# A change to a kernel

A Trainium2 kernel in raw Bass for eight cores. Each change is traced through the code before it is run; then its result is given, and at the end why.

## The inputs

From the reference program:

~~~python
D_MODEL = 1024
BATCH = 8
SEQ = 2048
DEPTH = 1
DEC_BATCH = 16
DEC_SEQ = 16
PAST_LEN = 2048
CHUNK = 64
RET_HEADS = 4
RET_DK = 128
RET_DV = 128
RET_THETA = 10000.0
RET_W = RET_HEADS * RET_DV
SWA_HEADS = 8
SWA_KV_HEADS = 2
SWA_HD = 64
SWA_REP = SWA_HEADS // SWA_KV_HEADS
SWA_WINDOW = 128
SWA_NB = SWA_WINDOW // CHUNK
SWA_ROT_DIM = SWA_HD // 4
SWA_THETA = 500000.0
SWA_W = SWA_HEADS * SWA_HD
MIX_W = RET_W + SWA_W
D_FF = 4 * D_MODEL
PROJ_SPLITS = (RET_HEADS * RET_DK, RET_HEADS * RET_DK, RET_W, RET_W, SWA_W, SWA_KV_HEADS * SWA_HD, SWA_KV_HEADS * SWA_HD)
PROJ_OFFSETS = tuple(int(o) for o in np.cumsum(PROJ_SPLITS)[:-1])
PROJ_W = int(sum(PROJ_SPLITS))
ALPHA = (2.0 * DEPTH) ** 0.25
BETA = (8.0 * DEPTH) ** -0.25
LN_EPS = 1e-5
GN_EPS = 1e-5
NEG_INF = -1e30
def setup_inputs(seed: int = 0) -> dict:
    key = jax.random.key(seed)
    ks = jax.random.split(key, 16)
    win = min(SWA_WINDOW, PAST_LEN)
    f32 = jnp.float32
    return {
        "x_prompt": jax.random.normal(ks[0], (BATCH, SEQ, D_MODEL), f32),
        "x_sample": jax.random.normal(ks[1], (DEC_BATCH, DEC_SEQ, D_MODEL), f32),
        "cache_swa_k": jax.random.normal(ks[2], (DEPTH, DEC_BATCH, win, SWA_KV_HEADS, SWA_HD), f32),
        "cache_swa_v": jax.random.normal(ks[3], (DEPTH, DEC_BATCH, win, SWA_KV_HEADS, SWA_HD), f32),
        "state_ret": 0.5 * jax.random.normal(ks[4], (DEPTH, DEC_BATCH, RET_HEADS, RET_DK, RET_DV), f32),
        "w_in": jax.random.normal(ks[5], (DEPTH, D_MODEL, PROJ_W), f32) * D_MODEL ** -0.5,
        "ret_gn_w": 1.0 + 0.02 * jax.random.normal(ks[6], (DEPTH, RET_W), f32),
        "swa_sinks": 0.5 * jax.random.normal(ks[7], (DEPTH, SWA_HEADS), f32),
        "w_out": jax.random.normal(ks[8], (DEPTH, MIX_W, D_MODEL), f32) * (MIX_W ** -0.5) * BETA,
        "ln1_w": 1.0 + 0.02 * jax.random.normal(ks[9], (DEPTH, D_MODEL), f32),
        "ln1_b": 0.02 * jax.random.normal(ks[10], (DEPTH, D_MODEL), f32),
        "w_up": jax.random.normal(ks[11], (DEPTH, D_MODEL, D_FF), f32) * D_MODEL ** -0.5,
        "w_down": jax.random.normal(ks[12], (DEPTH, D_FF, D_MODEL), f32) * (D_FF ** -0.5) * BETA,
        "ln2_w": 1.0 + 0.02 * jax.random.normal(ks[13], (DEPTH, D_MODEL), f32),
        "ln2_b": 0.02 * jax.random.normal(ks[14], (DEPTH, D_MODEL), f32),
    }
~~~

## The kernel

This version passes the check below. Parts that the changes do not touch are left out, as marked.

~~~python
import contextlib
import numpy as np
import concourse.bass as bass
import concourse.mybir as mybir
from concourse.bass_utils import run_bass_kernel_spmd
F32 = mybir.dt.float32
BF16 = mybir.dt.bfloat16
AF = mybir.ActivationFunctionType
ALU = mybir.AluOpType
AX = mybir.AxisListType
D = 1024
SEQ = 2048
NTP = 16
NT = 17
# ... lines 15 to 73 left out
NS = NT
def tile_of(s):
    return NTP if s == 0 else s - 1
def rows_of(t):
    return 64 if t == NTP else 128
def chunk_index(s, cc):
    return 0 if s == 0 else 2 * s - 1 + cc
def chunks_of(s):
    return (0,) if s == 0 else (0, 1)
def key_chunks(s, cc):
# ... lines 84 to 91 stand in the diff
DN0 = [0]
# ... lines 93 to 101 stand in the diff
def y_index(t, u=None):
    return [x for v in range(15, 20) for x in parts(v)].index(t)
def build_nc():
    nc = bass.Bass("TRN2", target_bir_lowering=False)
    def din(name, shape):
        return nc.dram_tensor(name, list(shape), F32, kind="ExternalInput").ap()
    def dout(name, shape):
        return nc.dram_tensor(name, list(shape), F32, kind="ExternalOutput").ap()
    xp = din("xp", [SEQ, D])
# ... lines 111 to 129 left out
    y_p = dout("y_p", [SEQ, D])
    y_s = dout("y_s", [2, 16, D])
# ... lines 132 to 138 left out
    with es:
        def sem(name):
            return es.enter_context(nc.semaphore(name))
# ... lines 142 to 148 left out
        WB = sb("WB", [128, 8192], BF16)
        Wo = WB[:, :].rearrange("p (k e) -> p k e", k=8)
        yacc = sb("yacc", [128, NT, D], F32)
        lnw_b = sb("lnw_b", [128, D], F32)
        lnb_b = sb("lnb_b", [128, D], F32)
# ... lines 154 to 158 left out
        lmv4 = sb("lmv4", [128, 4, 2], F32)
# ... lines 160 to 164 left out
        PB = [es.enter_context(nc.psum_tensor("pb%d" % i, [128, 512], F32)) for i in range(8)]
# ... lines 166 to 175 left out
        xb = [sb1("xb%d" % i, [128, D], BF16) for i in range(2)]
# ... lines 177 to 195 left out
        S = sb1("S", [128, 4, 128], F32)
# ... lines 197 to 201 left out
        on = sb1("on", [128, 512], F32)
# ... lines 203 to 230 left out
        x1T += [sb("x1T%d" % b, [128, 8, BCOL[b]], BF16) for b in range(2, 5)]
# ... lines 232 to 234 left out
        lrs4 = sb("lrs4", [128, 4], F32)
        mrs4 = sb("mrs4", [128, 4], F32)
        nmr4 = sb("nmr4", [128, 4], F32)
        d_ctab, d_cms, d_id, d_gn, d_ln1, d_ln2, d_sink, d_xc = (sem(n) for n in ("d_ctab", "d_cms", "d_id", "d_gn", "d_ln1", "d_ln2", "d_sink", "d_xc"))
        d_win = {n: sem("d_win_" + n) for n in GROUPS}
# ... lines 240 to 247 stand in the diff
        d_wdn = [[sem("d_wdn%d_%d" % (i, k)) for k in range(4)] for i in range(2)]
        d_x1T = pair("d_x1T")
        (g_xs0, g_init, g_sink, g_q, g_k, g_S, g_lve, g_lrs0, g_lrs, g_lnw, g_x1, g_ts, g_gve, g_grs, g_mix, g_qtm0, g_qtm, g_kS,
         g_os, g_hT, g_e1, g_e2, g_e3, g_rs2, g_w2) = (sem(n) for n in (
             "g_xs0", "g_init", "g_sink", "g_q", "g_k", "g_S", "g_lve", "g_lrs0", "g_lrs", "g_lnw", "g_x1", "g_ts", "g_gve", "g_grs",
# ... lines 253 to 260 stand in the diff
             "v_rq", "v_rk", "v_sr", "v_sq", "v_sk", "v_skf", "v_mx", "v_nm", "v_den", "v_rden", "v_pvn", "v_tr", "v_mask", "v_S", "v_gst",
             "v_gmv", "v_gate", "v_gn", "v_oadd", "v_lst", "v_lmv", "v_lst2", "v_st2", "v_w2", "v_yadd", "v_y"))
        s_ph2 = sem("s_ph2")
        BANK = {"sq": 0, "skv": 1, "q": 2, "k": 0, "v": 1, "g": 2}
# ... lines 265 to 270 stand in the diff
        def n_qkT(s):
            return 16 * (s // 2) if s % 2 == 0 else 16 * (s // 2 + 1)
        def n_PT(s, cc):
            return 16 * (s + 1 if cc == 0 else s)
        def wup(bi, i):
            if bi == 0:
                p = WA[:, i * 2048:(i + 1) * 2048]
            elif i < 3:
                p = WA[:, 16384 + i * 2048:16384 + (i + 1) * 2048]
            else:
                p = wsp[:, :]
            return p.rearrange("p (k e) -> p k e", k=8)
        def wdn(bi, fc):
# ... lines 284 to 289 stand in the diff
            return 4 + n % 4
        def rows_y(t):
            return slice(64, 96) if t == NTP else slice(0, 128)
        def tensor_program(pe):
            def proj(s, name):
# ... lines 295 to 298 left out
                for kc in range(8):
                    ins = pe.matmul(PB[BANK[name]][0:R, 0:c1 - c0], lhsT=xT[s % 2][:, kc, 0:R], rhs=w_in_sb(name)[:, kc, :],
                                    start=(kc == 0), stop=(kc == 7))
# ... lines 302 to 315 stand in the diff
            def proj_q(s):
                if s >= 1:
                    pe.wait_ge(v_gate, s)
# ... lines 319 to 328 left out
            def ret_scores(s):
                R, p = rows_of(tile_of(s)), s % 2
                if s == 0:
                    pe.wait_ge(v_tr, TR["qk"])
                else:
# ... lines 334 to 339 stand in the diff
                ins.then_inc(p_sc, 1)
            def ret_outputs(s):
                R, p = rows_of(tile_of(s)), s % 2
                pe.wait_ge(v_mask, s + 1)
                pe.wait_ge(a_v, s + 1)
                if s == NS - 1:
                    pe.wait_ge(v_gn, s)
                elif s >= 1:
                    pe.wait_ge(v_pvn, s)
                if s == 0:
                    pe.wait_ge(a_Sb, 2)
                    pe.wait_ge(g_qtm, 2)
                elif s >= 2:
                    pe.wait_ge(a_Sb, s + 1)
# ... lines 354 to 363 left out
                for b, (r0, r1) in enumerate(spans):
                    if b == 1:
                        pe.wait_ge(v_S, 1)
# ... lines 367 to 370 left out
            def swa_scores(s, cc):
                p, ci = s % 2, chunk_index(s, cc)
                pe.wait_ge(d_sq[p], 48 * (s // 2 + 1))
                if ci >= 1:
                    pe.wait_ge(a_ex, ci)
# ... lines 376 to 398 left out
            def swa_values(s):
                if s == 0:
                    pe.wait_ge(d_cv, 64)
                for cc in chunks_of(s):
                    if s == NS - 1:
                        pe.wait_ge(v_tr, TR["P%d" % cc])
                    else:
                        pe.wait_ge(d_PT[cc], n_PT(s, cc))
                pe.wait_ge(a_V, s + 1)
# ... lines 408 to 419 left out
                for cc in range(2):
                    nk = key_chunks(s, cc)
                    c = 2 * (s - 1) + cc
                    for hf in range(2):
                        sl = (hf * 2 + cc) * 65
                        for k in range(nk):
                            for g in range(2):
                                gs = slice(64 * g, 64 * g + 64)
                                ins = pe.matmul(PB[B_PV[g]][:, sl:sl + 65], lhsT=PT[cc][gs, k * 2 + hf, :],
                                                rhs=Vr[gs, (c - nk + 1 + k) % 8, 0:65], start=(k == 0), stop=(k == nk - 1))
                ins.then_inc(p_pv, 1)
            def out_proj(s):
                R, p = rows_of(tile_of(s)), s % 2
                if s < NS - 1:
                    pe.wait_ge(d_mr[p], 16 * (s // 2 + 1))
                else:
                    pe.wait_ge(v_tr, TR["mix"])
                if s == 0:
                    pe.wait_ge(a_wo, 8)
                    pe.wait_ge(g_os, 1)
                elif s >= NS - 2:
                    pe.wait_ge(v_tr, TR["o%d" % s])
# ... lines 442 to 452 stand in the diff
                            lhsT = mixT[p][:, kc, 0:R]
                        elif s == 0:
                            lhsT = swaT[0][:, (kc - 4) * 64:(kc - 3) * 64]
# ... lines 456 to 462 stand in the diff
                for j in range(nb):
                    ins = pe.transpose(PBb[bank][:, j * R:(j + 1) * R], src[0:R, j * 128:(j + 1) * 128], ident[0:R, 0:R])
                ins.then_inc(p_tr, 1)
            def qk_first():
                pe.wait_ge(d_id, 16)
                pe.wait_ge(g_k, 1)
                transposes(B_SC, qk_tm[0], 64, 8)
            def P_last(cc):
                pe.wait_ge(a_ex, chunk_index(NS - 1, 1) + 1)
# ... lines 472 to 487 left out
            def mlp_up(u, fcs=range(8)):
                grp, b = u // 5, u % 5
                bi, use, ncol = grp % 2, 16 * (grp // 2 + 1), BCOL[b]
                if u == 0 and fcs[0] == 0:
                    pe.wait_ge(v_gate, NS)
                    pe.wait_ge(v_S, n_kv(NS - 1))
                if grp == 0 and fcs[0] == 0:
                    last = X1_ORDER.index(BLK[b][-1])
                    for n in (last - 1, last):
                        pe.wait_ge(d_x1T[n % 2], n_x(n))
                for fc in fcs:
                    n = 8 * u + fc
                    if n >= 2:
                        pe.wait_ge(a_hr, n - 1)
# ... lines 502 to 564 left out
        def scalar_program(act):
            def sq_copy(s):
# ... lines 567 to 570 left out
                act.copy(sqk_tm[0:R, 0:512].rearrange("p (r g d) -> p g r d", r=4, g=2),
                         PB[BANK["sq"]][0:R, :].rearrange("p (g r d) -> p g r d", g=2, r=4)).then_inc(a_sq, 1)
            def skv_copies(s):
# ... lines 574 to 586 left out
                ins.then_inc(a_V, 1)
                if s in (0, NS - 1):
                    if s:
                        act.wait_ge(d_x1T[0], n_x(6))
                    act.copy(skf[0:R, :], bank[0:R, 0:128]).then_inc(a_kvf, 1)
                    act.copy(svf[0:R, :], bank[0:R, 128:256]).then_inc(a_kvf, 1)
            def exps(s, cc):
                ci = chunk_index(s, cc)
                act.wait_ge(v_nm, ci + 1)
                if n_PT(s, cc) > 16:
                    act.wait_ge(d_PT[cc], n_PT(s, cc) - 16)
                if s == 0:
                    act.wait_ge(g_init, 1)
                    Pv = P[0][:, 0:384].rearrange("p (k g j) -> p k g j", k=3, g=2)
                    for g in range(2):
                        bank = PB[B_SWA[g]]
# ... lines 603 to 605 left out
                    ins.then_inc(a_ex, 1)
# ... lines 607 to 609 left out
                for g in range(2):
                    for hf in range(2):
                        o = cc * 4 + g * 2 + hf
                        ins = act.activation(Pv[:, 0:nk, hf, g, :],
# ... lines 614 to 619 stand in the diff
                act.activation(sexp[s % 2][:, 0:w], ts[:, 0:w], AF.Exp).then_inc(a_sexp, 1)
            def v_decay(s):
                R = rows_of(tile_of(s))
# ... lines 623 to 626 left out
                for h in range(4):
                    ins = act.activation(v2[s % 2][0:R, h * 128:(h + 1) * 128], PB[BANK["v"]][0:R, h * 128:(h + 1) * 128],
                                         AF.Copy, scale=dv[:, h:h + 1])
                ins.then_inc(a_v, 1)
            def gate_tanh(s):
# ... lines 632 to 635 left out
                act.activation(gw[s % 2][0:R, :], PB[BANK["g"]][0:R, :], AF.Tanh, scale=0.5).then_inc(a_th, 1)
            def state_cast(s):
                if s == 0:
                    for b in range(2):
                        act.wait_ge(d_st[b], 16)
                        act.copy(Sb_s[b][:, :, :], S_s[b][:, :, :]).then_inc(a_Sb, 1)
                elif s >= 2:
                    act.wait_ge(v_S, n_kv(s - 1))
                    act.wait_ge(p_o, s)
                    act.copy(Sb[:, :, :], S[:, :, :]).then_inc(a_Sb, 1)
            def ln_normalise(s):
# ... lines 647 to 649 left out
                act.activation(yacc[0:R, t, :], yacc[0:R, t, :], AF.Identity, bias=nmr[0:R, :], scale=lrs[0:R, :]).then_inc(a_lnn, 1)
            def scale_w_out(kcs):
                if kcs[0] == 0:
                    act.wait_ge(d_gn, 16)
                    act.mul(gcol, gcol, 0.5 / ALPHA).then_inc(a_gcol, 1)
                    act.wait_ge(a_gcol, 1)
                    act.wait_ge(d_wo, 48)
                for kc in kcs:
                    if kc < 4:
                        act.activation(Wo[:, kc, :], yacc[:, 8 + kc, :], AF.Copy, scale=gcol[:, kc:kc + 1]).then_inc(a_wo, 1)
                    else:
                        act.mul(Wo[:, kc, :], yacc[:, 8 + kc, :], 1.0 / ALPHA).then_inc(a_wo, 1)
            def x1_cast(t):
                n, R = X1_ORDER.index(t), rows_of(t)
                act.wait_ge(g_x1, n + 1)
                if n >= 2:
                    act.wait_ge(d_x1T[n % 2], n_x(n - 2))
# ... lines 667 to 670 left out
                act.copy(x1bf[n % 2][0:R, :], yacc[0:R, t, :]).then_inc(a_x1bf, 1)
            def relu(u, fc):
# ... lines 673 to 676 left out
                act.activation(hr[n % 2][:, 0:ncol], PB[up_bank(fc)][:, 0:ncol], AF.Relu).then_inc(a_hr, 1)
            def y_normalise(u, ti):
                t = parts(u)[ti]
                rs = rows_y(t)
                act.wait_ge(g_rs2, (u - 15) + 1 if u < NU - 1 else 5 + ti)
                act.activation(yacc[rs, t, :], yacc[rs, t, :], AF.Identity, bias=nmr4[rs, ti:ti + 1],
                               scale=lrs4[rs, ti:ti + 1]).then_inc(a_n2, 1)
# ... lines 684 to 688 left out
            for s in range(NS):
# ... lines 690 to 702 left out
                    v_decay(s + 1)
                if s == 1:
                    scale_w_out(range(4, 8))
# ... lines 706 to 711 stand in the diff
                relu(0, fc)
            x1_cast(BLK[2][0])
            for u in range(1, NU):
                for fc in range(8):
                    relu(u, fc)
                    if 2 <= u <= 3 and fc < len(BLK[u + 1]):
                        x1_cast(BLK[u + 1][fc])
                    if u == 1 and fc == 7:
                        x1_cast(BLK[2][1])
# ... lines 721 to 731 stand in the diff
            def rope_sq(s):
                R, rtb = rows_of(tile_of(s)), rtab[s % 2]
                ps = PB[BANK["sq"]][0:R, :].rearrange("p (h d) -> p h d", d=64)[:, :, 0:16]
                dve.wait_ge(d_rtab[s % 2], 16 * (s // 2 + 1))
                dve.wait_ge(a_sq, s + 1)
                TT(srA[0:R, 0:8, :].rearrange("p h (two i) -> p h two i", two=2), ps.rearrange("p h (two i) -> p h two i", two=2),
                   rtb[0:R, 192:200].unsqueeze(1).unsqueeze(1).broadcast_to([R, 8, 2, 8]), op=ALU.mult)
                TT(srB[0:R, 0:8, :], ps, rtb[0:R, 200:216].unsqueeze(1).broadcast_to([R, 8, 16]), op=ALU.mult).then_inc(v_sr, 1)
# ... lines 740 to 745 left out
                TT(out[:, :, :, 8:16], A[:, :, :, 8:16], B[:, :, :, 0:8], op=ALU.add).then_inc(v_sq, 1)
            def rope_sk(s):
                R, rtb = rows_of(tile_of(s)), rtab[s % 2]
                ps = PB[BANK["skv"]][0:R, 0:128].rearrange("p (h d) -> p h d", d=64)[:, :, 0:16]
                dve.wait_ge(a_V, s + 1)
                if s in (0, NS - 1):
                    dve.wait_ge(a_kvf, 2 if s == 0 else 4)
                TT(srA[0:R, 8:10, :].rearrange("p h (two i) -> p h two i", two=2), ps.rearrange("p h (two i) -> p h two i", two=2),
                   rtb[0:R, 192:200].unsqueeze(1).unsqueeze(1).broadcast_to([R, 2, 2, 8]), op=ALU.mult)
                TT(srB[0:R, 8:10, :], ps, rtb[0:R, 200:216].unsqueeze(1).broadcast_to([R, 2, 16]), op=ALU.mult).then_inc(v_sr, 1)
# ... lines 756 to 760 left out
                TT(out[:, :, 8:16], A[:, :, 8:16], B[:, :, 0:8], op=ALU.add).then_inc(v_sk, 1)
                if s in (0, NS - 1):
                    outf = heads(skf[0:R, :])
                    TT(outf[:, :, 0:8], A[:, :, 0:8], B[:, :, 8:16], op=ALU.add)
                    TT(outf[:, :, 8:16], A[:, :, 8:16], B[:, :, 0:8], op=ALU.add).then_inc(v_skf, 1)
            def rope_products(s, name, done):
# ... lines 767 to 770 left out
                TT(h4(rB[0:R, :]), h4(bank), rtb[0:R, 64:192].unsqueeze(1).broadcast_to([R, 4, 128]), op=ALU.mult).then_inc(done, 1)
# ... lines 772 to 844 left out
            def ret_mask(s):
# ... lines 846 to 852 left out
                TT(scT[0:R, :, 0:R], h4(PB[B_SC][0:R, :])[:, :, 0:R], cm, op=ALU.mult).then_inc(v_mask, 1)
            def state_update(s):
                if s == 0:
                    for b in range(2):
                        dve.wait_ge(g_S, b + 1)
                        dve.wait_ge(p_kv, b + 1)
                        TT(S_s[b][:, :, :], S_s[b][:, :, :], h4(PB[B_SC][:, :]), op=ALU.add).then_inc(v_S, 1)
                    return
                dve.wait_ge(p_kv, n_kv(s))
                if s == 1:
                    dve.wait_ge(d_rets[0], 16)
                    dve.tensor_copy(S[:, :, :], h4(PB[B_SC][:, :])).then_inc(v_S, 1)
                else:
                    dve.wait_ge(g_S, s + 1)
                    TT(S[:, :, :], S[:, :, :], h4(PB[B_SC][:, :]), op=ALU.add).then_inc(v_S, 1)
# ... lines 868 to 877 left out
            def gate(s):
                R, p = rows_of(tile_of(s)), s % 2
                dve.wait_ge(a_th, s + 1)
                dve.scalar_tensor_tensor(gw[p][0:R, :], gw[p][0:R, :], 1.0, PB[BANK["g"]][0:R, :], op0=ALU.add,
                                         op1=ALU.mult).then_inc(v_gate, 1)
            def gn_gate(s):
# ... lines 884 to 888 left out
                for h in range(4):
                    hs = slice(h * 128, (h + 1) * 128)
                    ins = dve.scalar_tensor_tensor(on[0:R, hs], PB[B_O][0:R, hs], gmv[0:R, h, 0:1], gw[p][0:R, hs],
                                                   op0=ALU.subtract, op1=ALU.mult)
                ins.then_inc(v_gn, 1)
# ... lines 894 to 904 stand in the diff
                ln_stats(s, yacc[:, t, :], R)
            def ln_stats(n, src, R):
                for hf in range(2):
                    ins = dve.bn_stats(lst[0:R, hf, :], src[0:R, hf * 512:(hf + 1) * 512])
# ... lines 909 to 911 left out
            def y_add(u, ti):
                t = parts(u)[ti]
                rs, b = rows_y(t), u % 5
                if u < 5:
                    dve.wait_ge(a_x1bf, X1_ORDER.index(t) + 1)
                    if t == NTP:
                        dve.wait_ge(d_xc, 32)
                for hf in range(2):
                    n = DN0[u] + 2 * ti + hf
                    dve.wait_ge(p_dn, n + 1)
                    if u >= 5:
                        dve.wait_ge(v_yadd, DN0[u - 5] + 2 * ti + hf + 1)
                    ysl = yacc[rs, t, hf * 512:(hf + 1) * 512]
                    if u < 5:
                        dve.scalar_tensor_tensor(ysl, ysl, ALPHA, PB[dn_bank(n)][rs, :], op0=ALU.mult, op1=ALU.add).then_inc(v_yadd, 1)
                    else:
                        TT(ysl, ysl, PB[dn_bank(n)][rs, :], op=ALU.add).then_inc(v_yadd, 1)
            def y_stats(u, ti):
                t = parts(u)[ti]
                rs, k = rows_y(t), y_index(t)
                dve.wait_ge(v_yadd, DN0[u] + 2 * ti + 2)
                if ti == 0 and u >= 16:
                    dve.wait_ge(g_rs2, u - 15)
                for hf in range(2):
                    ins = dve.bn_stats(lst4[rs, ti, hf, :], yacc[rs, t, hf * 512:(hf + 1) * 512])
                ins.then_inc(v_lst2, 1)
# ... lines 938 to 943 stand in the diff
                dve.wait_ge(a_n2, y_index(t) + 1)
                dve.wait_ge(d_ln2, 32)
# ... lines 946 to 951 stand in the diff
                TT(yacc[rs, t, :], yacc[rs, t, :], lnb_b[rs, :], op=ALU.add).then_inc(v_y, 1)
            rope_sq(0)
            rope_sk(0)
# ... lines 955 to 987 left out
            values_normalise(NS - 1)
            residual(NS - 2)
# ... lines 990 to 1017 stand in the diff
                i = s % 2
                if s >= 2:
                    pool.wait_ge(d_xT[i], 16 * (s // 2))
                pool.dma_start(out=xb[i][:, :], in_=xp[(s - 1) * 128:s * 128, :]).then_inc(d_xb[i], 16)
# ... lines 1022 to 1025 left out
            def rope_add(s, name, off):
# ... lines 1027 to 1029 left out
                TT(out[:, :, 0:64], A[:, :, 0:64], B[:, :, 64:128], op=ALU.add)
                return TT(out[:, :, 64:128], A[:, :, 64:128], B[:, :, 0:64], op=ALU.add)
            def rope_q(s):
                pool.wait_ge(v_rq, s + 1)
                if s >= 2:
                    if s >= 3:
                        pool.wait_ge(d_qkT[s % 2], n_qkT(s - 2))
                    pool.wait_ge(p_kv, s)
                rope_add(s, "q", 0).then_inc(g_q, 1)
            def rope_k(s):
                pool.wait_ge(v_rk, s + 1)
                rope_add(s, "k", 512).then_inc(g_k, 1)
            def state_scale(s):
                if s == 0:
                    for b in range(2):
                        pool.wait_ge(a_Sb, b + 1)
                        TT(S_s[b][:, :, :], S_s[b][:, :, :], C("gc_s").unsqueeze(2).broadcast_to([128, 4, 128]),
                           op=ALU.mult).then_inc(g_S, 1)
                elif s >= 2:
                    pool.wait_ge(a_Sb, s + 1)
                    TT(S[:, :, :], S[:, :, :], C("gc").unsqueeze(2).broadcast_to([128, 4, 128]), op=ALU.mult).then_inc(g_S, 1)
            def ln_rstd(s):
                R = rows_of(tile_of(s))
                pool.wait_ge(v_lmv, s + 1)
                if s >= 1:
                    pool.wait_ge(a_lnn, s)
                TT(lve[0:R, :], lmv[0:R, 1:2], C("epsl", R), op=ALU.add).then_inc(g_lve, 1)
# ... lines 1057 to 1129 left out
            pool.memset(yacc[0:64, NTP, :], 0.0).then_inc(g_xs0, 1)
            pool.wait_ge(g_xs0, 1)
            for b in range(2):
                pool.dma_start(out=xb[0][b * 32:b * 32 + 16, :], in_=xs[b]).then_inc(d_xb[0], 16)
# ... lines 1134 to 1158 left out
            pool.dma_start(out=yacc[:, 8:12, :], in_=w_out[0:512, :].rearrange("(k p) m -> p k m", p=128)).then_inc(d_wo, 16)
            for g in range(2):
                pool.dma_start(out=yacc[64 * g:64 * g + 64, 12:16, :],
                               in_=w_out[512 + g * 256:768 + g * 256, :].rearrange("(r d) m -> d r m", d=64)).then_inc(d_wo, 16)
            pool.wait_ge(d_sink, 32)
            pool.tensor_scalar(nsink[:, :], snk, -1.0, None, op0=ALU.mult).then_inc(g_sink, 1)
            pool.tensor_scalar(nsink_s[:, :], snk_s, -1.0, None, op0=ALU.mult).then_inc(g_sink, 1)
            pool.wait_ge(g_sink, 2)
            pool.wait_ge(d_ctab, 16)
            rope_q(0)
            rope_k(0)
# ... lines 1170 to 1177 stand in the diff
                if s >= 2:
                    ln_rstd(s - 2)
                if s == 1:
# ... lines 1181 to 1200 left out
            def square(u, fc):
                n, ncol = 8 * u + fc, BCOL[u % 5]
                pool.wait_ge(a_hr, n + 1)
                if fc == 0 and u >= 2:
                    pool.wait_ge(p_dn, DN0[u - 1])
                TT(hT[u % 2][:, fc, 0:ncol], hr[n % 2][:, 0:ncol], hr[n % 2][:, 0:ncol], op=ALU.mult).then_inc(g_hT, 1)
            n_e = [0]
            def y_rstd(c0, c1, n_st, n_norm):
                pool.wait_ge(v_st2, n_st)
                if n_norm:
                    pool.wait_ge(a_n2, n_norm)
                n_e[0] += 1
                pool.tensor_scalar(lve4[:, c0:c1], lmv4[:, c0:c1, 1], LN_EPS, None, op0=ALU.add).then_inc(g_e1, 1)
                pool.wait_ge(g_e1, n_e[0])
                TT(lrs4[:, c0:c1], lve4[:, c0:c1], nh4[:, c0:c1], op=ALU.pow).then_inc(g_e2, 1)
                pool.wait_ge(g_e2, n_e[0])
                TT(mrs4[:, c0:c1], lmv4[:, c0:c1, 0], lrs4[:, c0:c1], op=ALU.mult).then_inc(g_e3, 1)
                pool.wait_ge(g_e3, n_e[0])
                TT(nmr4[:, c0:c1], mrs4[:, c0:c1], neg4[:, c0:c1], op=ALU.mult).then_inc(g_rs2, 1)
            def y_weight(u, ti):
                t = parts(u)[ti]
                pool.wait_ge(a_n2, y_index(t) + 1)
                TT(yacc[:, t, :], yacc[:, t, :], lnw_b[:, :], op=ALU.mult).then_inc(g_w2, 1)
            def y_before(u):
                return sum(len(parts(v)) for v in range(15, u))
# ... lines 1226 to 1232 left out
            for u in range(2, NU):
                for fc in range(8):
# ... lines 1235 to 1238 left out
                    if u in LOAD_AT and fc % every == 0 and LOAD_AT[u][1] + fc // every < 8:
                        grp, i = LOAD_AT[u][0], LOAD_AT[u][1] + fc // every
                        if i == 0 and grp >= 2:
                            pool.wait_ge(p_dn, DN0[u - 1])
                        if i < 4:
# ... lines 1244 to 1259 stand in the diff
                    sp.wait_ge(g_xs0, 1)
                    for b in range(2):
                        sp.dma_start(out=yacc[b * 32:b * 32 + 16, NTP, :], in_=xs[b]).then_inc(d_x[0], 16)
                else:
                    t = s - 1
                    if t in (6, 7):
                        sp.wait_ge(p_pv, 1)
# ... lines 1267 to 1280 stand in the diff
            def sq_transposes(s):
                i, t = s % 2, tile_of(s)
                sp.wait_ge(v_sk, s + 1)
                if s >= 2:
                    sp.wait_ge(p_ss, 2 * s - 3)
                for cc in range(2):
                    if s == 0:
                        sp.dma_start_transpose(out=sqT[0][:, cc * 64:cc * 64 + 64].rearrange("p (r q) -> p r q", r=4),
                                               in_=sqk_tm[cc * 32:cc * 32 + 16, 0:512]).then_inc(d_sq[i], 16)
                    else:
                        sp.dma_start_transpose(out=sqT[i][:, cc * 256:cc * 256 + 256].rearrange("p (r q) -> p r q", r=4),
                                               in_=sqk_tm[cc * 64:cc * 64 + 64, 0:512]).then_inc(d_sq[i], 16)
                R, sk0 = rows_of(t), (3 if s == 0 else t % 4) * 128
                sp.dma_start_transpose(out=skT[:, sk0:sk0 + R].unsqueeze(1), in_=sqk_tm[0:R, 512:640]).then_inc(d_sq[i], 16)
            def qk_transpose(s):
# ... lines 1296 to 1299 left out
                sp.dma_start_transpose(out=qkT[i][:, :, 0:R], in_=qk_tm[i][0:R, :]).then_inc(d_qkT[i], 16)
            def P_transpose(s, cc):
                sp.wait_ge(a_ex, chunk_index(s, cc) + 1)
                if s >= 1:
                    sp.wait_ge(p_pv, s)
                nb = 3 if s == 0 else 6
                sp.dma_start_transpose(out=PT[cc][:, 0:nb, :], in_=P[cc][:, 0:nb * 128]).then_inc(d_PT[cc], 16)
            def o_transposes(s):
                i = s % 2
                sp.wait_ge(v_pvn, s + 1)
                if s == 0:
                    sp.dma_start_transpose(out=osT.unsqueeze(1), in_=o_sb[:, 0:128]).then_inc(d_os, 16)
                    return
                if s == 1:
                    sp.wait_ge(g_os, 1)
                if s >= 2:
                    sp.wait_ge(p_op, 2 * (s - 1))
                for rr in range(2):
                    sp.dma_start_transpose(out=swaT[i][:, rr * 256:rr * 256 + 256].rearrange("p (f q) -> p f q", f=4),
                                           in_=o_sb[rr * 64:rr * 64 + 64, :]).then_inc(d_ms[i], 16)
            def mix_transpose(s):
# ... lines 1321 to 1324 left out
                sp.dma_start_transpose(out=mixT[i][:, :, 0:R], in_=mix_tm[0:R, :]).then_inc(d_mr[i], 16)
            def x1_transpose(t):
                n = X1_ORDER.index(t)
                sp.wait_ge(a_x1bf, n + 1)
                if t == NTP:
                    for b in range(2):
                        sp.dma_start_transpose(out=x1T[0][:, :, 384 + 16 * b:400 + 16 * b],
                                               in_=x1bf[n % 2][32 * b:32 * b + 16, :]).then_inc(d_x1T[n % 2], 16)
                        sp.dma_start(out=yacc[64 + 16 * b:80 + 16 * b, NTP, :],
                                     in_=yacc[32 * b:32 * b + 16, NTP, :]).then_inc(d_xc, 16)
# ... lines 1335 to 1348 left out
            for b in range(2):
                sp.dma_start(out=S_s[b][:, :, :], in_=st_in[b].rearrange("h d e -> d h e")).then_inc(d_st[b], 16)
            sq_transposes(0)
# ... lines 1352 to 1357 stand in the diff
            for b in range(2):
                sp.dma_start(out=k_s[b], in_=skf[b * 32:b * 32 + 16, :]).then_inc(d_kvs, 16)
# ... lines 1360 to 1377 stand in the diff
                        sp.dma_start(out=ret_s[b].rearrange("h d e -> d h e"), in_=S_s[b][:, :, :]).then_inc(d_rets[b], 16)
                mix_transpose(s)
                if s == 0:
                    sp.dma_start(out=lnw_b[:, :], in_=ln1w.broadcast_to([128, D])).then_inc(d_ln1, 16)
                    sp.dma_start(out=lnb_b[:, :], in_=ln1b.broadcast_to([128, D])).then_inc(d_ln1, 16)
# ... lines 1383 to 1385 left out
            sp.wait_ge(a_kvf, 4)
            sp.dma_start(out=k_p, in_=skf[:, :]).then_inc(d_kvp, 16)
            sp.dma_start(out=v_p, in_=svf[:, :]).then_inc(d_kvp, 16)
            sp.wait_ge(v_S, n_kv(NS - 1))
# ... lines 1390 to 1394 left out
            for t in range(6, NTP):
                x1_transpose(t)
            sp.wait_ge(g_x1, NS)
            sp.dma_start(out=lnw_b[:, :], in_=ln2w.broadcast_to([128, D])).then_inc(d_ln2, 16)
            sp.dma_start(out=lnb_b[:, :], in_=ln2b.broadcast_to([128, D])).then_inc(d_ln2, 16)
            n = 0
            for u in range(15, NU):
                for t in parts(u):
                    sp.wait_ge(v_y, y_index(t) + 1)
                    if t < NTP:
                        sp.dma_start(out=y_p[t * 128:(t + 1) * 128, :], in_=yacc[:, t, :]).then_inc(d_y, 16)
                        n += 16
                    else:
                        for b in range(2):
                            sp.dma_start(out=y_s[b], in_=yacc[64 + 16 * b:80 + 16 * b, NTP, :]).then_inc(d_y, 16)
                            n += 16
            sp.wait_ge(d_y, n)
        with nc.Block() as block:
            block.tensor(tensor_program)
            block.scalar(scalar_program)
            block.vector(vector_program)
            block.gpsimd(gpsimd_program)
# ... lines 1417 to 1419 left out
def kernel(x_prompt, x_sample, cache_swa_k, cache_swa_v, state_ret, w_in, ret_gn_w, swa_sinks,
# ... lines 1421 to 1449 left out
    y_p = np.stack([rs[c]["y_p"] for c in range(8)], axis=0)
    y_s = np.concatenate([rs[c]["y_s"] for c in range(8)], axis=0)
# ... lines 1452 to 1458 left out
~~~

## The check

Each version is built for the chip and then run in the instruction-level simulator with its race detector on. The run must end, and the outputs must be finite and agree with the reference within bounds. A version can fail by a data race, a semaphore race, a deadlock, NaN or inf, wrong values, a read of memory that it has not written, or a refusal by the build. The simulator fills memory that was never written with NaN and refuses most reads of bytes that still belong to an earlier tile.

## Change 1, to the kernel above

~~~diff
--- before.py
+++ after.py
@@ -84,8 +84,8 @@
     return min(3, 2 * (s - 1) + cc + 1)
 def n_kv(s):
     return s + 2
-BLK = [[0, 1, 2], [3, 4, 5], [6, 7, 8], [9, 10, 11], [12, 13, 14, 15]]
-BCOL = [416, 384, 384, 384, 512]
+BLK = [[0, 1, 2], [3, 4, 5], [6, 7, 8], [9, 10, 11, 12], [13, 14, 15]]
+BCOL = [416, 384, 384, 512, 384]
 NU = 20
 def parts(u):
     return BLK[u % 5] + ([NTP] if u % 5 == 0 else [])
@@ -93,9 +93,9 @@
 for _u in range(NU):
     DN0.append(DN0[-1] + 2 * len(parts(_u)))
 UNIT_SEQ = [("down", 0)]
-for _u in range(2, NU):
+for _u in range(2, NU - 1):
     UNIT_SEQ += [("up", _u), ("down", _u - 1)]
-UNIT_SEQ.append(("down", NU - 1))
+UNIT_SEQ += [("down", NU - 2), ("up", NU - 1), ("down", NU - 1)]
 LOAD_AT = {3: (1, 0), 4: (1, 4), 6: (2, 0), 7: (2, 3), 8: (2, 6), 11: (3, 0), 12: (3, 3), 13: (3, 6)}
 X1_ORDER = [NTP] + list(range(NTP))
 BLOCK_OF = {t: b for b, tl in enumerate(BLK) for t in tl}
@@ -240,8 +240,9 @@
         d_wo = sem("d_wo")
         def pair(name):
             return [sem(name + "%d" % i) for i in range(2)]
-        d_rtab, d_xb, d_xT, d_x, d_qkT, d_sq, d_PT, d_mr, d_ms, d_st, d_rets = (pair(n) for n in (
-            "d_rtab", "d_xb", "d_xT", "d_x", "d_qkT", "d_sq", "d_PT", "d_mr", "d_ms", "d_st", "d_rets"))
+        d_x = [sem("d_x%d" % i) for i in range(3)]
+        d_rtab, d_xb, d_xT, d_qkT, d_sq, d_PT, d_mr, d_ms, d_st, d_rets = (pair(n) for n in (
+            "d_rtab", "d_xb", "d_xT", "d_qkT", "d_sq", "d_PT", "d_mr", "d_ms", "d_st", "d_rets"))
         d_os, d_ck, d_ckT, d_cv, d_kvs, d_kvp, d_retp, d_y = (sem(n) for n in (
             "d_os", "d_ck", "d_ckT", "d_cv", "d_kvs", "d_kvp", "d_retp", "d_y"))
         d_wup = [[sem("d_wup%d_%d" % (i, k)) for k in range(4)] for i in range(2)]
@@ -253,8 +254,8 @@
              "g_mix", "g_qtm0", "g_qtm", "g_kS", "g_os", "g_hT", "g_e1", "g_e2", "g_e3", "g_rs2", "g_w2"))
         p_proj, p_sc, p_o, p_kv, p_ss, p_pv, p_op, p_up, p_dn, p_tr = (sem(n) for n in (
             "p_proj", "p_sc", "p_o", "p_kv", "p_ss", "p_pv", "p_op", "p_up", "p_dn", "p_tr"))
-        (a_gcol, a_wo, a_sq, a_V, a_kvf, a_v, a_th, a_Sb, a_ex, a_sexp, a_lnn, a_x1bf, a_hr, a_n2) = (sem(n) for n in (
-            "a_gcol", "a_wo", "a_sq", "a_V", "a_kvf", "a_v", "a_th", "a_Sb", "a_ex", "a_sexp", "a_lnn", "a_x1bf",
+        (a_gcol, a_wo, a_sq, a_V, a_kvf, a_v, a_th, a_Sb, a_ex, a_sexp, a_lnn, a_xb, a_x1bf, a_hr, a_n2) = (sem(n) for n in (
+            "a_gcol", "a_wo", "a_sq", "a_V", "a_kvf", "a_v", "a_th", "a_Sb", "a_ex", "a_sexp", "a_lnn", "a_xb", "a_x1bf",
             "a_hr", "a_n2"))
         (v_rq, v_rk, v_sr, v_sq, v_sk, v_skf, v_mx, v_nm, v_den, v_rden, v_pvn, v_tr, v_mask, v_S, v_gst, v_gmv, v_gate, v_gn, v_oadd,
          v_lst, v_lmv, v_lst2, v_st2, v_w2, v_yadd, v_y) = (sem(n) for n in (
@@ -265,6 +266,8 @@
         B_SC, B_O, B_SWA, B_PV = 3, 4, (5, 6), (7, 4)
         def n_x(s):
             return 16 * ((s + 1) // 2) if s % 2 else 32 + 16 * (s // 2)
+        def n_xf(s):
+            return 16 * (s // 3 + 1) + (16 if s % 3 == 0 else 0)
         def n_ms(s):
             return 32 * ((s + 1) // 2) if s % 2 else 32 * (s // 2)
         TR = {"qk": 1, "P0": 2, "P1": 3, "o15": 4, "mix": 5, "o16": 6}
@@ -284,6 +287,8 @@
             if bi == 0:
                 return WA[:, 8192 + fc * 1024:8192 + (fc + 1) * 1024]
             return WB[:, fc * 1024:(fc + 1) * 1024]
+        def op_bank(s, hf):
+            return (1, B_SC)[hf] if s < NS - 2 else hf
         def up_bank(fc):
             return 2 + fc % 2
         def dn_bank(n):
@@ -302,14 +307,12 @@
                 ins.then_inc(p_proj, 1)
             def proj_sq(s):
                 pe.wait_ge(d_xT[s % 2], 16 * (s // 2 + 1))
-                if s >= 3:
-                    pe.wait_ge(v_oadd, 2 * (s - 3) + 1)
                 if s >= 1:
                     pe.wait_ge(v_rk, s)
                 proj(s, "sq")
             def proj_skv(s):
                 if s >= 3:
-                    pe.wait_ge(v_oadd, 2 * (s - 3) + 2)
+                    pe.wait_ge(v_oadd, 2 * (s - 3) + 1)
                 if s >= 1:
                     pe.wait_ge(a_v, s)
                 proj(s, "skv")
@@ -334,6 +337,8 @@
                     pe.wait_ge(d_qkT[p], n_qkT(s))
                 if s >= 1:
                     pe.wait_ge(v_S, n_kv(s - 1))
+                if s >= 2:
+                    pe.wait_ge(v_oadd, 2 * (s - 2) + 2)
                 for h in range(4):
                     ins = pe.matmul(PB[B_SC][0:R, h * 128:h * 128 + R], lhsT=qkT[p][:, 4 + h, 0:R], rhs=qkT[p][:, h, 0:R],
                                     start=True, stop=True)
@@ -442,11 +447,16 @@
                 else:
                     pe.wait_ge(d_ms[p], n_ms(s))
                 for hf in range(2):
-                    if hf == 0 and s + 2 < NS:
-                        pe.wait_ge(v_rk, s + 3)
-                    elif hf == 1 and s + 2 < NS:
+                    if s < NS - 2 and hf == 0:
                         pe.wait_ge(a_v, s + 3)
-                    elif s >= 1:
+                    elif s < NS - 2:
+                        pe.wait_ge(v_S, n_kv(s + 1))
+                    elif s == NS - 2 and hf == 0:
+                        pe.wait_ge(v_rk, NS)
+                    elif s == NS - 2:
+                        pe.wait_ge(a_v, NS)
+                        pe.wait_ge(v_oadd, 2 * (s - 1) + 1)
+                    else:
                         pe.wait_ge(v_oadd, 2 * (s - 1) + hf + 1)
                     for kc in range(8):
                         if kc < 4:
@@ -456,7 +466,7 @@
                         else:
                             o = ((kc - 4) % 2) * 256 + ((kc - 4) // 2) * 128
                             lhsT = swaT[p][:, o:o + 128]
-                        ins = pe.matmul(PB[hf][0:R, :], lhsT=lhsT, rhs=Wo[:, kc, hf * 512:(hf + 1) * 512],
+                        ins = pe.matmul(PB[op_bank(s, hf)][0:R, :], lhsT=lhsT, rhs=Wo[:, kc, hf * 512:(hf + 1) * 512],
                                         start=(kc == 0), stop=(kc == 7))
                     ins.then_inc(p_op, 1)
             def transposes(bank, src, R, nb):
@@ -614,6 +624,10 @@
                                              PB[B_SWA[g]][:, hf * 256:hf * 256 + nk * 64].rearrange("p (k j) -> p k j", k=nk),
                                              AF.Exp, bias=nm[s % 2][:, o:o + 1], scale=0.125)
                 ins.then_inc(a_ex, 1)
+            def x_cast(s):
+                act.wait_ge(d_x[s % 3], n_xf(s))
+                act.wait_ge(d_xT[s % 2], 16 * (s // 2))
+                act.copy(xb[s % 2][:, :], yacc[:, s - 1, :]).then_inc(a_xb, 1)
             def sink_exp(s):
                 w = 2 if s == 0 else 8
                 act.wait_ge(g_ts, s + 1)
@@ -706,6 +720,8 @@
                 sink_exp(s)
                 if nxt:
                     gate_tanh(s + 1)
+                if s + 3 < NS:
+                    x_cast(s + 3)
                 if 3 <= s < 10:
                     x1_cast(X1_ORDER[s - 3])
             for fc in range(8):
@@ -721,11 +737,15 @@
                         ln_normalise(NS - 2)
                         ln_normalise(NS - 1)
                         x1_cast(BLK[2][2])
-                    if u >= 17 and fc % 2 == 1 and fc // 2 < len(parts(u - 2)):
+                    if u in (17, 18) and fc % 2 == 1 and fc // 2 < len(parts(u - 2)):
                         y_normalise(u - 2, fc // 2)
-            for u in (NU - 2, NU - 1):
-                for ti in range(len(parts(u))):
-                    y_normalise(u, ti)
+                    if u == NU - 1 and fc % 2 == 1:
+                        y_normalise(NU - 2, fc // 2)
+                if u == NU - 2:
+                    for ti in range(len(parts(NU - 3))):
+                        y_normalise(NU - 3, ti)
+            for ti in range(2):
+                y_normalise(NU - 1, ti)
         def vector_program(dve):
             TT = dve.tensor_tensor
             n_sr = [0]
@@ -894,11 +914,11 @@
             def residual(s):
                 t = tile_of(s)
                 R = rows_of(t)
-                dve.wait_ge(d_x[s % 2], n_x(s))
+                dve.wait_ge(d_x[s % 3], n_xf(s))
                 for hf in range(2):
                     dve.wait_ge(p_op, 2 * s + hf + 1)
                     ysl = yacc[0:R, t, hf * 512:(hf + 1) * 512]
-                    TT(ysl, ysl, PB[hf][0:R, :], op=ALU.add).then_inc(v_oadd, 1)
+                    TT(ysl, ysl, PB[op_bank(s, hf)][0:R, :], op=ALU.add).then_inc(v_oadd, 1)
                 dve.wait_ge(v_oadd, 2 * s + 2)
                 if s >= 1:
                     dve.wait_ge(g_lrs, s)
@@ -938,6 +958,7 @@
                 dve.wait_ge(v_lst2, k + 1)
                 dve.bn_aggr(lmv4[rs, ti, :], lst4[rs, ti, :, :]).then_inc(v_st2, 1)
             n_w2 = [0]
+            n_rstd = 7
             def y_weight(u, ti):
                 t = parts(u)[ti]
                 rs = rows_y(t)
@@ -946,6 +967,19 @@
                 TT(yacc[rs, t, :], yacc[rs, t, :], lnw_b[rs, :], op=ALU.mult).then_inc(v_w2, 1)
                 n_w2[0] += 1
                 dve.wait_ge(v_w2, n_w2[0])
+            def y_centre_weight(u, ti):
+                t = parts(u)[ti]
+                dve.wait_ge(v_st2, y_index(t) + 1)
+                dve.wait_ge(d_ln2, 32)
+                dve.scalar_tensor_tensor(yacc[:, t, :], yacc[:, t, :], lmv4[:, ti, 0:1], lnw_b[:, :], op0=ALU.subtract,
+                                         op1=ALU.mult).then_inc(v_w2, 1)
+                n_w2[0] += 1
+                dve.wait_ge(v_w2, n_w2[0])
+            def y_scale_bias(u, ti):
+                t = parts(u)[ti]
+                dve.wait_ge(g_e2, n_rstd)
+                dve.scalar_tensor_tensor(yacc[:, t, :], yacc[:, t, :], lrs4[:, ti:ti + 1], lnb_b[:, :], op0=ALU.mult,
+                                         op1=ALU.add).then_inc(v_y, 1)
             def y_bias(u, ti):
                 t = parts(u)[ti]
                 rs = rows_y(t)
@@ -990,28 +1024,34 @@
             o_copy(NS - 1)
             residual(NS - 1)
             for kind, u in UNIT_SEQ:
-                if kind == "up":
-                    if u >= 17:
-                        for ti in range(len(parts(u - 2))):
-                            y_weight(u - 2, ti)
-                            y_bias(u - 2, ti)
-                elif u < NU - 1:
+                if kind == "up" and u in (17, 18):
+                    for ti in range(len(parts(u - 2))):
+                        y_weight(u - 2, ti)
+                        y_bias(u - 2, ti)
+                if kind == "up" and u == NU - 1:
+                    for ti in range(len(parts(NU - 2))):
+                        y_weight(NU - 2, ti)
+                        y_bias(NU - 2, ti)
+                if kind == "down" and u < NU - 1:
                     for ti in range(len(parts(u))):
                         y_add(u, ti)
                         if u >= 15:
                             y_stats(u, ti)
-            for ti in range(4):
-                y_add(NU - 1, ti)
-                y_stats(NU - 1, ti)
-                if ti < 3:
-                    dve.wait_ge(g_w2, ti + 1)
-                    y_bias(NU - 2, ti)
-            for ti in range(4):
-                if ti < 2:
-                    dve.wait_ge(g_w2, 4 + ti)
-                else:
-                    y_weight(NU - 1, ti)
-                y_bias(NU - 1, ti)
+                        if u == NU - 2 and ti < 3:
+                            dve.wait_ge(g_w2, ti + 1)
+                            y_bias(NU - 3, ti)
+            u = NU - 1
+            for ti in range(2):
+                y_add(u, ti)
+                y_stats(u, ti)
+            dve.wait_ge(g_w2, 4)
+            y_bias(u, 0)
+            y_add(u, 2)
+            y_stats(u, 2)
+            y_centre_weight(u, 2)
+            y_scale_bias(u, 2)
+            dve.wait_ge(g_w2, 5)
+            y_bias(u, 1)
         def gpsimd_program(pool):
             TT = pool.tensor_tensor
             def load_xb(s):
@@ -1170,8 +1210,6 @@
             sample_keys()
             for s in range(NS):
                 nxt = s + 1 < NS
-                if 1 <= s < NS - 2:
-                    load_xb(s + 2)
                 state_scale(s)
                 if s == 0:
                     sample_queries()
@@ -1244,16 +1282,20 @@
                             load_up(grp, i)
                         else:
                             load_down(grp, i - 4)
-                    if u >= 17 and fc == 0:
+                    if u in (17, 18) and fc == 0:
                         y_rstd(0, len(parts(u - 2)), y_before(u - 1), y_before(u - 2))
-            y_rstd(0, 3, y_before(NU - 1), y_before(NU - 2))
-            pool.wait_ge(d_ln2, 32)
-            for ti in range(3):
-                y_weight(NU - 2, ti)
-            for ti in range(4):
-                y_rstd(ti, ti + 1, y_before(NU - 1) + ti + 1, y_before(NU - 1))
-                if ti < 2:
-                    y_weight(NU - 1, ti)
+                    if u == NU - 2 and fc == 7:
+                        pool.wait_ge(d_ln2, 32)
+                        y_rstd(0, len(parts(u - 1)), y_before(u), y_before(u - 1))
+                        for ti in range(len(parts(u - 1))):
+                            y_weight(u - 1, ti)
+                        y_rstd(0, len(parts(u)), y_before(u + 1), y_before(u))
+            u = NU - 1
+            y_rstd(0, 1, y_before(u) + 1, y_before(u))
+            y_weight(u, 0)
+            y_rstd(1, 2, y_before(u) + 2, y_before(u))
+            y_rstd(2, 3, y_before(u) + 3, y_before(u))
+            y_weight(u, 1)
         def sync_program(sp):
             def load_x(s):
                 if s == 0:
@@ -1267,14 +1309,17 @@
                         sp.wait_ge(d_rets[1], 16)
                     if t >= 7:
                         sp.wait_ge(a_wo, 8)
-                    sp.dma_start(out=yacc[:, t, :], in_=xp[t * 128:(t + 1) * 128, :]).then_inc(d_x[s % 2], 16)
+                    sp.dma_start(out=yacc[:, t, :], in_=xp[t * 128:(t + 1) * 128, :]).then_inc(d_x[s % 3], 16)
             def load_rtab(s):
                 if s >= 2:
                     sp.wait_ge(v_rk, s - 1)
                 sp.dma_start(out=rtab[s % 2][:, :], in_=rtab_d[tile_of(s)]).then_inc(d_rtab[s % 2], 16)
             def x_transpose(s):
                 R, i = rows_of(tile_of(s)), s % 2
-                sp.wait_ge(d_xb[i], n_x(s))
+                if s < 3:
+                    sp.wait_ge(d_xb[i], n_x(s))
+                else:
+                    sp.wait_ge(a_xb, s - 2)
                 if s >= 2:
                     sp.wait_ge(p_proj, NGRP * (s - 1))
                 sp.dma_start_transpose(out=xT[i][:, :, 0:R], in_=xb[i][0:R, :]).then_inc(d_xT[i], 16)
@@ -1352,6 +1397,7 @@
             x_transpose(1)
             load_x(0)
             load_x(1)
+            load_x(2)
             sp.dma_start(out=gcol, in_=gnw).then_inc(d_gn, 16)
             sp.wait_ge(v_skf, 1)
             sp.wait_ge(a_kvf, 2)
@@ -1360,18 +1406,19 @@
                 sp.dma_start(out=v_s[b], in_=svf[b * 32:b * 32 + 16, :]).then_inc(d_kvs, 16)
             x_transpose(2)
             for s in range(NS - 1):
+                if s + 3 < NS:
+                    load_x(s + 3)
                 if s + 2 < NS:
                     load_rtab(s + 2)
-                    load_x(s + 2)
+                if s >= 1:
+                    o_transposes(s - 1)
                 if 1 <= s < NS - 2:
                     x_transpose(s + 2)
-                if s >= 1:
-                    o_transposes(s - 1)
                 sq_transposes(s + 1)
                 P_transpose(s, 0)
+                if s >= 1:
+                    P_transpose(s, 1)
                 qk_transpose(s + 1)
-                if s >= 1:
-                    P_transpose(s, 1)
                 if s == 0:
                     for b in range(2):
                         sp.wait_ge(v_S, b + 1)
~~~

### Trace

1. The diff, in order.
 - `BLK`/`BCOL`: tile 12 moves from block 4 to block 3; columns become 512 and 384. `parts`, `DN0`, `BLOCK_OF`, `y_index` and `x1T` sizes follow.
 - `UNIT_SEQ`: ends `up 18, down 17, down 18, up 19, down 19`.
 - Semaphores: `d_x` becomes three; `a_xb` is new; `n_xf` is new.
 - `op_bank`: `out_proj` goes to banks 1 and 3 for s < 15, and banks 0 and 1 for s = 15, 16. Waits change in `proj_sq`, `proj_skv`, `ret_scores`, `out_proj`.
 - ACT: `x_cast` fills `xb` from `yacc`; `y_normalise` calls are rearranged.
 - DVE: `residual` uses `n_xf` and `op_bank`; `y_centre_weight` and `y_scale_bias` are new; the tail is reordered.
 - Pool: `load_xb` leaves the loop; the `y_rstd`/`y_weight` tail changes.
 - SP: `load_x` runs three ahead, `x_transpose` waits on `a_xb`, and transposes are reordered.

2. Block sizes. `parts` lengths per group are 4, 3, 3, 4, 3. `x1T` 3 and 4 swap 8192 and 6144 bytes per partition, so the sum stays. ACT's casts run 16, 0..5 in the loop, then 6, 7, 8, then u = 2 gives 9..12 and u = 3 gives 13..15, which is `X1_ORDER`. `mlp_up` for b = 3 waits on n = 12 and 13, the positions of tiles 11 and 12. The waits SP makes before filling these buffers are partly left out; the printed lines show no conflict.

3. `d_x` counts. s = 0 adds 32 to `d_x[0]`; `n_xf(0)` = 32. s = 3 makes 48, and `n_xf(3)` = 16*2+16 = 48. s = 15: 32 + 5*16 = 112, and the formula gives 16*6+16 = 112. s = 16: loads 1, 4, 7, 10, 13, 16 give 96 = 16*6. Can load s+3 fill the wait for load s? For s >= 3, SP has passed `x_transpose(s)`, which waits for `a_xb` >= s-2, hence for `x_cast(s)`, hence for load s. For s = 0 to 2 no printed wait shows that chain; the Trainium skill warns about DMAs in flight on one semaphore. This leaves a possible hazard at loads 0 and 3, of the kind the earlier pairing also had with loads 0 and 2.

4. `xb`. `x_cast(3)` waits `d_xT[1]` >= 16, the transpose of s = 1; `x_cast(4)` waits `d_xT[0]` >= 32, those of 0 and 2. The transpose of s waits `a_xb` >= s-2: 1 for s = 3, 14 for s = 16. The cast reads `yacc[:, s-1, :]` before `residual(s)` rewrites it, through projection and `p_op`. That chain closes this place.

5. Output banks. Bank 1: `out_proj(s)` half 0 waits `a_v` s+3, so `v_decay(s+2)` has read it; `proj_skv(s+3)` waits `v_oadd` 2s+1. Bank 3: half 1 waits `v_S` n_kv(s+1), and `ret_scores(s+2)` waits `v_oadd` 2s+2. For s = 15, bank 0 waits `v_rk` 17, bank 1 waits `a_v` 17 and `v_oadd` 29; s = 16 waits 31 and 32. The full PE loop order is left out, so a cycle cannot be excluded there, but each printed handover of a bank is covered.

6. Tail counts. `y_before(16..19)` = 4, 7, 10, 14. `y_rstd` calls: u = 17 gives `g_rs2` 1, u = 18 fc 0 gives 2, fc 7 gives 3 and 4, then 5, 6, 7. `n_rstd = 7` therefore names the third single-tile call, column 2. `y_normalise(19, ti)` waits 5+ti, for ti = 0 and 1. `y_stats` of unit 19 waits `g_rs2` >= 4, so `lmv4` is free. Does Pool's wait for `v_st2` 14 at u = 18, fc 7 block `down 18`? Of Pool's increments, `down 18` itself waits only for unit 18's squares, and `up 19` comes later on PE. The position of `square` inside the loop is left out. DVE needs `g_w2` 1..3, which Pool issues before that wait. No cycle appears in the printed lines.

7. Unit 19 on DVE. Add and stats of column 0 and column 1, then `g_w2` 4 and `y_bias(u, 0)`, then column 2: `y_centre_weight` waits `v_st2` 17, its own value, and `y_scale_bias` waits `g_e2` 7. Pool reaches its third `y_rstd` after `v_st2` 17, so nothing waits in a circle. The algebra (y - mean)*w*rstd + b is the normalisation. Then `dve.wait_ge(g_w2, 5)` and `y_bias(u, 1)`.

8. Who counts the finished tiles? `v_y` is incremented by `y_bias` and `y_scale_bias` alike. Units 15 to 18 bring it to 14. `y_bias(19, 0)` makes 15 for tile 13. `y_scale_bias(19, 2)` makes 16 for tile 15. `y_bias(19, 1)` makes 17 for tile 14. The SP store loop is unchanged: `for t in parts(u): sp.wait_ge(v_y, y_index(t) + 1)`. `y_index` goes by list order: 13 → 14, 14 → 15, 15 → 16. So tile 14's store waits for 16.

9. Does another line delay that store? After the wait comes at once `out=y_p[t * 128:(t + 1) * 128, :], in_=yacc[:, t, :]`. Value 16 arrives with tile 15, before DVE issues `y_bias(19, 1)`, which writes `yacc[:, 14, :]`. Pool's `y_weight(u, 1)`, issued after the third `y_rstd`, also writes tile 14, and `y_scale_bias` waits only for `g_e2` 7, inside that `y_rstd`. Neither write precedes the store by any semaphore. The DMA's read and these writes touch the same SBUF bytes with nothing ordering them. Tile 15's store at 17 is safe.

10. Weighing. The `d_x` hazard of step 3 is only possible. The store of tile 14 is released by the wrong tile's increment in every schedule, since DVE's program order fixes 16 as tile 15. The forecast is a data race on `yacc[:, 14, :]` between SP's store and the DVE bias add, and Pool's weight multiply too; wrong rows of `y_p` would follow if it went unreported.

Verdict before the run: it fails with a data race (chance of passing: 4 in 100).

### Result

The version failed with a data race.

~~~text
RaceCondition: Single-core race (core 0)
READ(yacc) without proper synchronization with prior op WRITE(yacc) which is Pool instruction #504, but this READ is only synchronized with Pool instructions through #501. The current op is SDMA packets on HWDGE queue of SP (qSPDynamicHW) engines 0,1,2,3,4,5,6,7,8,9,10,11,12,13,14,15 (#253 on engine 0).
Prior Instruction I-9496 :  PL TensorTensor out=[dt.float32@yacc_set+14336:[[17408, 128], [1, 1024]]] in=[dt.float32@yacc_set+14336:[[17408, 128], [1, 1024]], dt.float32@lnw_b_set:[[1024, 128], [1, 1024]]] op=AluOpType.mult  update:S[g_w2]++1
Current Instruction I-10042 :  SP DMACopy out=[dt.float32@y_p_set+1835008:[[1024, 128], [1, 1024]]] in=[dt.float32@yacc_set+14336:[[17408, 128], [1, 1024]]] queue=qSPDynamicHW mode=Copy oob_is_err=True cce_op=AluOpType.bypass single_packet=False ant_dge_precooked=True  update:S[d_y]+=16
~~~

## Trying a fix

Steps 8 and 9 found this. Offset 14336 is tile 14; Pool #504 is `y_weight(u, 1)`. The store's `v_y` 16 comes from tile 15, which knows Pool only through `g_e2` 7, #501. The store order must follow DVE's order 13, 15, 14.

~~~diff
--- before.py
+++ after.py
@@ -1447,6 +1447,6 @@
             n = 0
             for u in range(15, NU):
-                for t in parts(u):
-                    sp.wait_ge(v_y, y_index(t) + 1)
+                for k, t in enumerate(parts(u) if u < NU - 1 else (13, 15, 14)):
+                    sp.wait_ge(v_y, y_index(parts(u)[0]) + k + 1)
                     if t < NTP:
                         sp.dma_start(out=y_p[t * 128:(t + 1) * 128, :], in_=yacc[:, t, :]).then_inc(d_y, 16)
~~~

The last three waits become 15, 16 and 17 for tiles 13, 15 and 14. Value 17 follows `y_bias(u, 1)`, which follows `g_w2` 5, so both writes of tile 14 precede its store. Earlier units keep their counts, and `d_y` still gains the same total. The run had already reached the second-last store; what remains is the last store and the comparison with the reference. Chance of passing: 90 in 100.

The patched version passed the check.

The pass confirms the cure in the simulator; the patched version was not run on a chip. Value 17 also covers ACT's `y_normalise`. No needless order is added and no part of the change is given up. "must follow DVE's order" is too strong: a wait for 17 in the old order would do. "only through `g_e2` 7" is false: DVE also waited for `g_w2` 4, but `g_e2` 7 is its latest wait on Pool.

## Why change 1 failed

A counting semaphore says how many increments came, not whose. `y_index` gives a tile's position in `parts` order, and that equals its count only while DVE finishes the tiles in that order. Before the change it did, through the two final loops over `ti`.

On a chip, as the Trainium skill's DMA page has it, the issuing sequencer's wait is what orders the store, so it may send unnormalised, unweighted or unbiased rows (not run).

The trace in hindsight. The forecast of a data race was right. Step 8 decided it by counting `v_y` in issue order against `y_index`, and step 9 named two late writers, one of them the reported one. It missed a third: ACT's `y_normalise(NU - 1, 1)` on tile 14, whose `a_n2` 16 is waited for by Pool's `y_weight(u, 1)` and not by anything before `v_y` 16.

Step 3's possible hazard on `d_x` can be closed for the data from printed lines. `residual(0)` also waits for `p_op` 1, whose `out_proj(0)` waits for `a_v` 3, and `v_decay(2)` comes on ACT after `x_cast(3)`, which waited for `d_x[0]` 48. The same chain, one and two tiles later, covers loads 1 and 2. The patched version keeps those lines and passed. Steps 2, 5 and 6 rested partly on left-out lines, as they said; the patched version, which alters only the store loop, answers their doubts in the simulator.

To carry over. When a change reorders the last writers of several tiles that share one counting semaphore, list the increments in program order and check that each consumer's wait value is at least the count that its own tile earns.
